# A change to a kernel

A Trainium2 kernel in raw Bass. Each change is traced through the code before it is run; then its result is given, and at the end why.

## The inputs

From the reference program:

~~~python
D_MODEL = 1024
BATCH = 1
SEQ = 256
DEPTH = 1
DEC_BATCH = 8
DEC_SEQ = 1
PAST_LEN = 2048
PAGE_SIZE = 128
N_META = 16
RET_HEADS = 4
RET_DK = 128
RET_DV = 256
RET_QK = RET_HEADS * RET_DK
RET_V = RET_HEADS * RET_DV
CHUNK = 128
LEAD_PAD = (-N_META) % CHUNK
ROPE_BASE = 10000.0
POOL_WINDOWS = (2, 4, 8, 16)
POOL_GROUPS = 4
POOL_GROUP_DIM = D_MODEL // 8
POOL_WIDTH = POOL_GROUPS * POOL_GROUP_DIM
POOL_BUF = max(POOL_WINDOWS) - 1
N_EXPERTS = 32
TOP_K = 4
D_FF = D_MODEL
SWIGLU_LIMIT = 7.0
SWIGLU_ALPHA = 1.702
MOE_BLOCK = 128
EPS = 1e-6
IN_WIDTHS = (RET_QK, RET_QK, RET_V, RET_V, POOL_WIDTH, D_MODEL, D_MODEL)
IN_TOTAL = sum(IN_WIDTHS)
IN_SPLITS = tuple(int(s) for s in np.cumsum(IN_WIDTHS)[:-1])
kernel_name = "gated_retention_pool_moe_step"
_drawn_inputs = setup_inputs
def setup_inputs(seed: int = 0) -> dict:
    key = jax.random.key(seed)
    ks = jax.random.split(key, 24)
    f32 = jnp.float32
    nrm = lambda k, shape, s: jax.random.normal(k, shape, f32) * s
    return {
        "x_prompt": nrm(ks[0], (BATCH, SEQ, D_MODEL), 1.0),
        "x_sample": nrm(ks[1], (DEC_BATCH, DEC_SEQ, D_MODEL), 1.0),
        "state_ret": nrm(ks[2], (DEPTH, DEC_BATCH, RET_HEADS, RET_DK, RET_DV), 0.5),
        "state_pool": nrm(ks[3], (DEPTH, DEC_BATCH, POOL_BUF, POOL_WIDTH), 1.0),
        "meta_tokens": nrm(ks[4], (N_META, D_MODEL), 1.0),
        "norm_mix": 1.0 + nrm(ks[5], (DEPTH, D_MODEL), 0.05),
        "w_in": nrm(ks[6], (DEPTH, D_MODEL, IN_TOTAL), D_MODEL ** -0.5),
        "ret_gn": 1.0 + nrm(ks[7], (DEPTH, RET_V), 0.05),
        "pool_w": nrm(ks[8], (DEPTH, POOL_GROUPS, POOL_GROUP_DIM, POOL_GROUP_DIM), POOL_GROUP_DIM ** -0.5),
        "pool_scale": 1.0 + nrm(ks[9], (DEPTH, POOL_WIDTH), 0.05),
        "w_ret_branch": nrm(ks[10], (DEPTH, RET_V, D_MODEL), RET_V ** -0.5),
        "w_pool_branch": nrm(ks[11], (DEPTH, POOL_WIDTH, D_MODEL), POOL_WIDTH ** -0.5),
        "w_out": nrm(ks[12], (DEPTH, D_MODEL, D_MODEL), D_MODEL ** -0.5),
        "norm_ffn": 1.0 + nrm(ks[13], (DEPTH, D_MODEL), 0.05),
        "w_router": nrm(ks[14], (DEPTH, D_MODEL, N_EXPERTS), D_MODEL ** -0.5),
        "b_router": nrm(ks[15], (DEPTH, N_EXPERTS), 0.01),
        "w_gate_up": nrm(ks[16], (DEPTH, N_EXPERTS, D_MODEL, 2 * D_FF), D_MODEL ** -0.5),
        "b_gate_up": nrm(ks[17], (DEPTH, N_EXPERTS, 2 * D_FF), 0.02),
        "w_down": nrm(ks[18], (DEPTH, N_EXPERTS, D_FF, D_MODEL), D_FF ** -0.5),
        "b_down": nrm(ks[19], (DEPTH, N_EXPERTS, D_MODEL), 0.02),
        "norm_final": 1.0 + nrm(ks[20], (D_MODEL,), 0.05),
    }
def setup_inputs(seed=0):
    import zlib
    import numpy as np
    out = dict(_drawn_inputs(seed))
    spreads = {}
    factors = {'b_gate_up': 5.648, 'b_down': 6.54}
    for name, (base, spread) in spreads.items():
        noise = np.random.default_rng([zlib.crc32(name.encode()), seed]).standard_normal(out[name].shape)
        drawn = base * np.exp(spread * noise) if base else spread * noise
        out[name] = __import__('jax').numpy.asarray(drawn.astype(out[name].dtype))
    for name, factor in factors.items():
        out[name] = (out[name] * factor).astype(out[name].dtype)
    return out
~~~

## The kernel

This version passes the check below. Parts that the changes do not touch are left out, as marked.

~~~python
from contextlib import ExitStack
import numpy as np
import concourse.bass as bass
from concourse import mybir
F32 = mybir.dt.float32
F32R = mybir.dt.float32r
I32 = mybir.dt.int32
U32 = mybir.dt.uint32
ALU = mybir.AluOpType
ACT = mybir.ActivationFunctionType
AX = mybir.AxisListType
P = 128
D = 1024
KD = D // P
NPR, NS, NM = 256, 8, 16
NT = NPR + NS
NA = NT + NM
H, DK, DV = 4, 128, 256
PG = 4
WINDOWS = (2, 4, 8, 16)
PBUF = 15
NE = 32
TOPK = 4
CAP = 64
NPASS = -(-NT // CAP)
NPAIR = NE // 2
ALPHA, LIMIT = 1.702, 7.0
EPS = 1e-6
PAST = 2048
FAR = 4096.0
UNIT = 2048
SLOT = 2 * UNIT
RING = 8
RING_EARLY = 6
KC = KD // 2
HEAD = [(0, "gu", k) for k in range(KC)] + [(1, "gu", k) for k in range(KC)]
DOWN = [(0, "dn", q) for q in range(KC)]
BODY = [(0, "gu", k) for k in range(KC)] + DOWN + [(1, "gu", k) for k in range(KC)]
LAST = HEAD + DOWN + [(1, "dn", q) for q in range(KC)]
PASS = len(HEAD) + (NPAIR - 2) * len(BODY) + len(LAST)
assert PASS % RING == 0 and 2 * len(BODY) % RING == 0 and NPAIR % 2 == 0
ADDS = KD * (NPAIR - 1)
GATHERS = NPAIR + 1
V0, K0, Q0, P0, G0, GA0, GB0 = 0, 8, 12, 16, 20, 28, 36
PROJ = [*range(8, 16), *range(4, 8), *range(0, 4), *range(24, 28), *range(16, 24), *range(28, 36), *range(36, 44)]
N_IN = len(PROJ)
T_POOL, T_YB, T_YA, T_OUT, T_END = 44, 48, 56, 64, 72
AUX_BANKS = {}
AUX_AFTER = {n: [] for n in range(-1, T_END)}
def _aux(after, name, banks):
    AUX_BANKS[name] = banks
    AUX_AFTER[after].append(name)
# ... lines 53 to 71 left out
AUX = [a for n in range(-1, T_END) for a in AUX_AFTER[n]]
AUX_AT = {a: i for i, a in enumerate(AUX)}
def bank_owner(i):
    last = 0
    for j in range(i):
        if set(AUX_BANKS[AUX[j]]) & set(AUX_BANKS[AUX[i]]):
            last = j + 1
    return last
CHUNKS = ([("in", n) for n in range(0, N_IN, 2)] + [("pb", c) for c in range(2)]
          + [("ret", c) for c in range(4)] + [("out", c) for c in range(4)])
MIX_SLOTS = 4
C_PB = N_IN // 2
C_RET, C_OUT = C_PB + 2, C_PB + 6
def last_tile(i):
    kind, c = CHUNKS[i]
    return {"in": c + 1, "pb": T_YB + 4 * c + 3, "ret": T_YA + 2 * c + 1, "out": T_OUT + 2 * c + 1}[kind]
ROOT_AFTER = {21: 0, 23: 1, 34: 2}
CONST = {}
_o = 0
for _n, _w in (("ident", 128), ("eps", 4), ("before", 128), ("ones", 128), ("iota", CAP), ("experts", NE), ("passes", 8),
               ("cos", NA), ("sin", NA), ("mask", H * P), ("q_dec", H * P), ("k_dec", H), ("meta_dec", 1),
               ("of_row", NS)):
    CONST[_n] = (_o, _w)
    _o += _w
N_CONST = _o + (-_o) % 4
EARLY = CONST["before"][0]
N_KEPT = CONST["cos"][0]
def constants():
    c = np.zeros((P, N_CONST), np.float32)
    def put(name, v):
        o, w = CONST[name]
        c[:, o:o + w] = v
# ... lines 104 to 118 left out
    put("mask", np.concatenate(mask, 1))
    put("q_dec", np.concatenate([np.exp((i + 1) * g[h]) for h in range(H)])[None])
    put("k_dec", np.exp((P - 1 - i)[:, None] * g[None]))
    meta, of_row = np.zeros((P, 1), np.float32), np.zeros((P, NS), np.float32)
    for h in range(H):
        meta[32 * h + NS:32 * h + NS + NM, 0] = np.exp((NM - 1 - np.arange(NM, dtype=np.float32)) * g[h])
        of_row[32 * h:32 * h + NS] = np.eye(NS)
    put("meta_dec", meta)
    put("of_row", of_row)
    put("eps", EPS)
    return c
def log_decay():
    return np.log1p(-np.exp2(np.float32(-5.0) - np.arange(H, dtype=np.float32))).astype(np.float32)
CHUNK_DEC = [float(np.exp(np.float32(P) * g)) for g in log_decay()]
STEP_DEC = [float(np.exp(g)) for g in log_decay()]
def build(nc, ins, outs):
    x_prompt, x_sample, state_ret, state_pool, meta = (
        ins[n] for n in ("x_prompt", "x_sample", "state_ret", "state_pool", "meta_tokens"))
    y_prompt, y_sample, ret_prompt, pool_prompt, ret_sample, pool_sample = outs
    with ExitStack() as ctx:
        def sem(name):
            return ctx.enter_context(nc.semaphore(name))
        mixer_only = ExitStack()
        def sb(name, n, dt=F32, where=ctx):
            return where.enter_context(nc.sbuf_tensor(name, [P, n], dt))
        def msb(name, n):
            return sb(name, n, F32, mixer_only)
        ring = sb("ring", RING_EARLY * SLOT)
        def slot(s):
            if s < RING_EARLY:
                return ring[:, s * SLOT:(s + 1) * SLOT]
            return late_ring[:, (s - RING_EARLY) * SLOT:(s - RING_EARLY + 1) * SLOT]
        def unit(u):
            return ring[:, u * UNIT:(u + 1) * UNIT]
        early = [4 * UNIT]
        def in_ring(n):
            o = early[0]
            early[0] += n
            assert early[0] <= 8 * UNIT
            return ring[:, o:o + n]
        state_s = in_ring(4 * H * DV).rearrange("p (s h v) -> p s h v", s=4, h=H)
        k_only = in_ring(2 * DK).rearrange("p (s d) -> p s d", s=2)
        rope_x = in_ring(2 * NA).rearrange("p (s t) -> p s t", s=2)
        rope_y = in_ring(2 * NA).rearrange("p (s t) -> p s t", s=2)
# ... lines 163 to 168 left out
        consts = sb("consts", N_KEPT)
        def const(name):
            o, w = CONST[name]
            return consts[:, o:o + w] if o < N_KEPT else mix_consts[:, o - N_KEPT:o - N_KEPT + w]
        ident, ones = const("ident"), const("ones")
        z_T = sb("z_T", KD * NT).rearrange("p (k t) -> p k t", k=KD)
        y_T = z_T
# ... lines 176 to 200 left out
        mix_consts = msb("mix_consts", N_CONST - N_KEPT)
# ... lines 202 to 222 left out
        ret_s = rs.rearrange("p (s h v) -> p s h v", s=2, h=H)
        sc = msb("sc", 2 * H * P)
        scores = sc.rearrange("p (c h i) -> p c h i", c=2, h=H)
        qd_all = msb("qd", 2 * H * P)
        qd = qd_all.rearrange("p (c h i) -> p c h i", c=2, h=H)
        match = qd_all[:, 0:3 * TOPK * NE].rearrange("p (t j e) -> p t j e", t=3, j=TOPK)
        pool_w = msb("pool_w", PG * P).rearrange("p (g e) -> p g e", g=PG)
        w_router = msb("w_router", KD * NE).rearrange("p (k e) -> p k e", k=KD)
        b_router = msb("b_router", NE)
        squares = qk[:, D:2 * D]
        squares_last, squares_sum = (sc[:, a:a + 3 * P] for a in (0, 3 * P))
        both_squares = sc[:, 0:6 * P]
        mixer_only.close()
        late_ring = sb("late_ring", (RING - RING_EARLY) * SLOT)
        x_T = sb("x_T", KD * P).rearrange("p (k j c) -> p k j c", k=KD, j=2)
        act_T = sb("act_T", 2 * KD * CAP).rearrange("p (j k c) -> p j k c", j=2, k=KD)
        h_raw = sb("h_raw", 2 * D).rearrange("p (j f) -> p j f", j=2)
        hg, hu, hs = (sb(n, KD * CAP).rearrange("p (m c) -> p m c", m=KD) for n in ("hg", "hu", "hs"))
        out_hi, out_lo = sb("out_hi", D, F32R), sb("out_lo", D, F32R)
# ... lines 242 to 254 left out
        psum = ctx.enter_context(nc.psum_tensor("psum", [P, 8, 512], F32))
        def banks(a, n=1):
            return psum[:, a:a + n].rearrange("p b c -> p (b c)")
        def y_tok(t):
            return banks((0, 2, 6)[t], 2)
        Y_HALVES = [(n, t) for n in range(2) for t in (0, 1, 2)]
# ... lines 261 to 272 left out
        tile_done, act_took, dve_took = sem("tile_done"), sem("act_took"), sem("dve_took")
        aux_done, aux_took, roped = sem("aux_done"), sem("aux_took"), sem("roped")
        pooled_ready, k_only_ready, k_meta_ready, few_cleared = (
            sem(n) for n in ("pooled_ready", "k_only_ready", "k_meta_ready", "few_cleared"))
        outer_read, o_s_ready, ret_out = sem("outer_read"), sem("o_s_ready"), sem("ret_out")
        spread_ready, spread_rooted = sem("spread_ready"), sem("spread_rooted")
        zeroed = sem("zeroed")
        y_squared, y_turned, xn_ready, router_ready, totals_done = (
            sem(n) for n in ("y_squared", "y_turned", "xn_ready", "router_ready", "totals_done"))
        squares_summed = sem("squares_summed")
        logits_done, neg_ready, exp_ready, chosen_ready, placed, passes_ready, place_ready = (
            sem(n) for n in ("logits_done", "neg_ready", "exp_ready", "chosen_ready", "placed", "passes_ready",
                             "place_ready"))
        dve_step, act_step, pool_step = sem("dve_step"), sem("act_step"), sem("pool_step")
        used, half_done = sem("used"), sem("half_done")
        one_hot_ready, pair_hot_ready, gated_ready, gathered, x_ready = (
            sem(n) for n in ("one_hot_ready", "pair_hot_ready", "gated_ready", "gathered", "x_ready"))
        raw_ready, hidden_turned, hidden_took, silu_ready, act_ready = (
            sem(n) for n in ("raw_ready", "hidden_turned", "hidden_took", "silu_ready", "act_ready"))
        gate_biased, gate_clipped, up_clipped = sem("gate_biased"), sem("gate_clipped"), sem("up_clipped")
# ... lines 293 to 303 left out
            def __init__(self, eng, s):
                self.eng, self.s, self.n, self.base = eng, s, 0, 0
            def __call__(self, ins):
                self.n += 1
                ins.then_inc(self.s, 1)
                return ins
            def wait(self):
                self.eng.wait_ge(self.s, self.n + self.base)
        def wait_taken(eng, n):
            if n < T_YB:
                eng.wait_ge(act_took, n + 1)
            else:
                eng.wait_ge(dve_took, n - T_YB + 1)
        TILES = ((0, P), (P, P), (2 * P, NS))
        gu_w = ins["w_gate_up"].rearrange("l e (k p i) f -> (l e) p k (i f)", p=P, i=2)
        dn_w = ins["w_down"].rearrange("l e (k p i) f -> (l e) p k (i f)", p=P, i=2)
        def chunk_slot(chunks, c, b=0):
            return (c if chunks is HEAD else len(HEAD) + b * len(BODY) + c) % RING
        def chunk_number(r, chunks, p, c):
            if chunks is HEAD:
                return PASS * r + c
            return PASS * r + len(BODY) * (p - 1) + len(HEAD) + c
        def counts(chunks, n, s, b=0):
            return sum(32 if chunks[c][1] == "dn" else 16 for c in range(n) if chunk_slot(chunks, c, b) == s)
        def chunk_there(r, chunks, p, c, b=0):
            s = chunk_slot(chunks, c, b)
            head, first, second, final = (counts(chunk, len(chunk), s, i) for chunk, i in (
                (HEAD, 0), (BODY, 0), (BODY, 1), (LAST, 0)))
            half = (first + second) // 2
            whole = (head + half * (NPAIR - 2) + final) * r
            if chunks is HEAD:
                return whole + counts(HEAD, c + 1, s)
            return whole + head + half * (p - b - 1) + first * b + counts(chunks, c + 1, s, b)
        def load_chunk(sp, chunks, p, c, b=0):
# ... lines 338 to 349 left out
            else:
                for f in range(2):
                    for i in range(2):
                        o = i * UNIT + f * D
                        src = dn_w[bass.ds(e + i, 1), :, k, f * D:(f + 1) * D].rearrange("a p f -> p (a f)")
                        sp.dma_start(slot(s)[:, o:o + D], src).then_inc(last_in if f else expert_in[s], 16)
        block = ctx.enter_context(nc.Block())
        @block.sync
        def _(sp):
# ... lines 359 to 397 left out
            for i in range(C_PB, len(CHUNKS)):
                mix_chunk(i)
            sp.wait_ge(dve_took, T_OUT - T_YB)
            for s in range(RING_EARLY, RING):
                load_chunk(sp, HEAD, None, s)
# ... lines 403 to 405 left out
            def stream(r, chunks, p, b=0):
                for c in range(len(chunks)):
                    sp.wait_ge(used, chunk_number(r, chunks, p, c) - RING + 1)
                    load_chunk(sp, chunks, p, c, b)
# ... lines 410 to 431 left out
        def _(pool):
# ... lines 433 to 452 left out
            def only_k(b):
                if b >= 2:
                    pool.wait_ge(aux_done, AUX_AT[("outer", b - 2)] + 1)
                nc.gpsimd.tensor_scalar(k_only[:, b % 2], k_few, const("of_row")[:, b:b + 1], None,
                                        ALU.mult).then_inc(k_only_ready, 1)
            pool.wait_ge(consts_in, 32)
            pool.wait_ge(aux_took, AUX_AT[("k", 3)] + 1)
            nc.gpsimd.tensor_scalar(k_meta, k_few, const("meta_dec"), None, ALU.mult).then_inc(k_meta_ready, 1)
            only_k(0)
            only_k(1)
            n = NM + NPR
            for g, w in enumerate(WINDOWS):
                pool.wait_ge(act_took, P0 + g + 1)
                src, lag = p_ext[:, g], 1
                for i in range(g + 1):
# ... lines 468 to 483 left out
            nc.gpsimd.tensor_tensor(w_router, w_router, norm_ffn.rearrange("p (k e) -> p k e", e=1).broadcast_to(
                [P, KD, NE]), ALU.mult).then_inc(router_ready, 1)
            pool.wait_ge(aux_took, AUX_AT[("o", 1)] + 1)
            nc.gpsimd.memset(both_squares, 0.0).then_inc(zeroed, 1)
# ... lines 488 to 512 left out
        def _(pe):
            mm = pe.matmul
            def aux(a):
# ... lines 516 to 561 left out
                elif kind == "o":
                    c = a[1]
                    before = ("s_meta",) if c == 0 else ("s_next", 0)
                    pe.wait_ge(aux_took, max(AUX_AT[("score", c)], AUX_AT[before]) + 1)
                    for h in range(H):
                        o = banks(bank, 2)[:, h * DV:(h + 1) * DV]
                        mm(o, scores[:, c, h], v_tok[:, c, h * DV:(h + 1) * DV], start=True, stop=False)
                        last = mm(o, qd[:, c, h], ret_s[:, c, h], start=False, stop=True)
                elif kind == "ptok":
                    pe.wait_ge(act_took, P0 + PG)
                    for g in range(PG):
                        pe.transpose(banks(bank)[0:PBUF, g * P:(g + 1) * P], p_ext[:, g, NM + NPR - PBUF:], ident)
# ... lines 574 to 587 left out
                    for t in range(2):
                        last = pe.transpose(banks(bank)[:, t * P:(t + 1) * P], normed[:, t, j * P:(j + 1) * P], ident)
                last.then_inc(aux_done, 1)
            def read_state(b):
                pe.wait_ge(aux_took, AUX_AT[("outer", b)] + 1)
                for h in range(H):
                    last = mm(psum[32 * h:32 * h + 32, 3, 0:DV], q_only[:, h, b], state_s[:, b % 4, h], start=b == 0,
                              stop=b == NS - 1)
                last.then_inc(outer_read, 1)
            def add_logits(d):
                pe.wait_ge(dve_took, T_OUT + d - T_YB + 1)
                for t in (0, 2, 1):
                    c0, n = TILES[t]
                    last = mm(psum[0:n, 3, t * NE:(t + 1) * NE], y_T[:, d, c0:c0 + n], w_router[:, d],
                              start=d == 0 and t == 0, stop=False)
                if d == KD - 1:
                    last.then_inc(logits_done, 1)
            def add_squares(of, final):
                for t in range(3):
                    last = mm(psum[:, 3, 3 * NE + t:3 * NE + t + 1], of[:, t * P:(t + 1) * P], ones[:, 0:1], start=False,
                              stop=final and t == 2)
                return last
            pe.wait_ge(ident_in, 16)
            for t in range(3):
                pe.wait_ge(x_in[t], 32 if t == 2 else 16)
                for k in range(KD):
                    last = pe.transpose(psum[:, k, t * P:(t + 1) * P], tok[:, t, k * P:(k + 1) * P], ident)
# ... lines 615 to 617 left out
            pe.wait_ge(kept, 2)
            pe.transpose(psum[:, 1, 0:28], rows[0:28, 0:P], ident[0:28, 0:28]).then_inc(params_turned, 1)
            pe.wait_ge(rstd_ready, 1)
            for t, n in enumerate((P, P, NS + NM)):
                last = mm(psum[:, 0, t * P:t * P + n], rstd[:, t:t + 1].broadcast_to([P, P]), ident[:, 0:n], start=True,
                          stop=True)
            last.then_inc(rstd_turned, 1)
            for n in range(T_END):
                if n >= 3:
                    wait_taken(pe, n - 3)
                o = psum[:, n % 3]
                if n < N_IN:
                    i, width = n // 2, (NA if n < G0 else NT)
                    w = unit(8 + i % MIX_SLOTS).rearrange("p (k n) -> p k n", k=KD)
                    cols = (n % 2) * P
                    x, nk = u_T, KD
                elif n < T_YB:
                    width, nk = NT, 1
                    if n == T_POOL:
                        pe.wait_ge(misc_in, 3 * 16)
                    g = n - T_POOL
                    pe.wait_ge(pooled_ready, g + 1)
                    mm(o[:, 0:NT], pool_w[:, g], pooled[:, g], start=True, stop=True).then_inc(tile_done, 1)
                    continue
                elif n < T_YA:
# ... lines 643 to 645 left out
                    if d == 0:
                        pe.wait_ge(act_took, T_YB)
                else:
                    d = n - (T_YA if n < T_OUT else T_OUT)
# ... lines 650 to 655 left out
                    if n == T_OUT:
                        pe.wait_ge(dve_took, T_OUT - T_YB)
                pe.wait_ge(wmix_in[i % MIX_SLOTS], 16 * (i // MIX_SLOTS + 1))
                if n == 0:
                    pe.wait_ge(rstd_row_ready, 1)
                if n == 1:
                    pe.wait_ge(params_ready, 1)
                    pe.wait_ge(kept, KD)
                for k in range(nk):
                    if n == 0:
                        pe.wait_ge(u_ready, k + 1)
                    last = mm(o[:, 0:width], w[:, k, cols:cols + P], x[:, k, 0:width], start=k == 0, stop=k == nk - 1)
                    if n > T_OUT and k == nk // 2 - 1:
                        if n == T_OUT + 1:
                            pe.wait_ge(router_ready, 1)
                        add_logits(n - T_OUT - 1)
                last.then_inc(tile_done, 1)
                for a in AUX_AFTER[n]:
                    aux(a)
                if 25 <= n < 25 + NS:
                    read_state(n - 25)
            pe.wait_ge(y_squared, KD - 1)
            add_squares(squares_sum, False)
            add_logits(KD - 1)
            pe.wait_ge(y_squared, KD)
            add_squares(squares_last, True).then_inc(squares_summed, 1)
            for t, (c0, n) in enumerate(TILES):
                for d in range(KD):
                    last = pe.transpose(banks((4, 6, 0)[t], 2)[0:n, d * P:(d + 1) * P], y_T[:, d, c0:c0 + n], ident)
                last.then_inc(y_turned, 1)
            def keep_busy(bank, n):
                for i in range(n):
                    mm(psum[:, bank, 0:NT], ident, y_T[:, i], start=True, stop=True)
# ... lines 689 to 692 left out
            mm(psum[:, 2, NE:3 * NE].rearrange("p (t e) -> p t e", t=2), ones, chosen[:, 0:1].broadcast_to([P, 2, NE]),
               start=False, stop=False)
            mm(psum[:, 2, 2 * NE:3 * NE], ones, chosen[:, 1], start=False, stop=True).then_inc(placed, 1)
            keep_busy(3, 1)
            def count_tokens():
                for t in range(3):
                    last = mm(psum[:, 3, 0:NE], ones, chosen[:, t], start=t == 0, stop=t == 2)
                last.then_inc(totals_done, 1)
# ... lines 701 to 720 left out
            def down_rows(s, hidden, q, f, n):
                for j in range(2):
                    w = slot(s)[:, j * UNIT + f * D + n * 512:j * UNIT + f * D + (n + 1) * 512]
                    last = mm(psum[j * CAP:(j + 1) * CAP, 4 + n], hidden[:, j, 2 * q + f], w, start=q == 0 and f == 0,
                              stop=q == KC - 1 and f == 1)
                if q == KC - 1 and f == 1 and n == 0:
                    last.then_inc(down_half, 1)
                return last
            def use_down(r, chunks, p, c, b=0):
                q = chunks[c][2]
                s = chunk_slot(chunks, c, b)
                pe.wait_ge(expert_in[s], chunk_there(r, chunks, p, c, b))
                order = [(f, n) for n in range(2) for f in range(2)] if q == KC - 1 else [(f, n) for f in range(2)
                                                                                          for n in range(2)]
                for f, n in order:
                    last = down_rows(s, act_T, q, f, n)
                last.then_inc(used, 1)
# ... lines 738 to 756 left out
            def turn_hidden(r, p, j):
                for m in range(KD):
                    if m % 4 == 0:
                        pe.wait_ge(raw_ready, 2 * NE * r + 4 * p + 2 * j + 1 + m // 4)
                    f0 = m // 2 * 2 * P + m % 2
                    last = pe.transpose(psum[:, 6 + m // 4, (m % 4) * P:(m % 4 + 1) * P],
                                        h_raw[:, j, f0:f0 - m % 2 + 2 * P:2], ident)
                last.then_inc(hidden_turned, 1)
            def gather(r, g, half, bank):
                if half == 0:
                    pe.wait_ge(one_hot_ready, GATHERS * r + g + 1)
                for k in range(4 * half, 4 * half + 4):
                    d0 = k // 2 * 2 * P + k % 2
                    for t in range(3):
                        last = mm(psum[:, bank + half, (k % 4) * P:(k % 4 + 1) * P],
                                  normed[:, t, d0:d0 - k % 2 + 2 * P:2],
                                  one_hot[:, t].rearrange("p j c -> p (j c)"), start=t == 0, stop=t == 2)
                last.then_inc(gathered, 1)
            def turn_gates(r):
                pe.wait_ge(gates_ready, r + 1)
                for t, (c0, n) in enumerate(TILES):
                    last = pe.transpose(psum[0:NE, 3, c0:c0 + n], gates[0:n, t], ident[0:n, 0:n])
                last.then_inc(gates_turned, 1)
            def turn_gated(r, p, bank):
                pe.wait_ge(gated_ready, NPAIR * r + p + 1)
                for t in range(3):
                    last = pe.transpose(psum[:, bank, t * P:(t + 1) * P], gated[:, t].rearrange("p j c -> p (j c)"), ident)
                last.then_inc(gated_turned, 1)
            def scatter(r, s, tiles, bias=False):
                for d in tiles:
                    if d >= 2:
                        pe.wait_ge(y_added, ADDS * r + KD * s + d)
                    o, c = psum[:, 6 + d % 2, 0:NT], slice(d * P, (d + 1) * P)
                    if bias:
                        mm(o, b_dn[0:NE, c], g_b[0:NE, :], start=True, stop=True).then_inc(scattered, 1)
                    else:
                        mm(o, out_hi[:, c], hot_T[:, :], start=True, stop=False)
                        mm(o, out_lo[:, c], hot_T[:, :], start=False, stop=True).then_inc(scattered, 1)
            def turn_y(t):
                c0, n = TILES[t]
                for d in range(KD):
                    mm(y_tok(t)[0:n, d * P:(d + 1) * P], y_T[:, d, c0:c0 + n], ident, start=d % 4 == 0, stop=False,
                       is_transpose=True)
            def top_up(n, t, hot, final):
                c0, rows_n = TILES[t]
                o, c = y_tok(t)[0:rows_n, n * 512:(n + 1) * 512], slice(n * 512, (n + 1) * 512)
                mm(o, hot[:, c0:c0 + rows_n], out_hi[:, c], start=False, stop=False)
                return mm(o, hot[:, c0:c0 + rows_n], out_lo[:, c], start=False, stop=final)
            def y_back(past):
                pe.wait_ge(y_kept, 3 * past + 3)
                for d in range(KD):
                    if d >= 2:
                        pe.wait_ge(y_restored, KD * past + d - 1)
                    for t, (c0, n) in enumerate(TILES):
                        last = pe.transpose(psum[:, 4 + d % 2, c0:c0 + n], y_rows[t][0:n, d * P:(d + 1) * P], ident[0:n, 0:n])
                    last.then_inc(y_returned, 1)
            def load_passes():
                pe.wait_ge(passes_ready, 1)
                return pe.value_load(passes_i[0:1, 0:1], min_val=1, max_val=NPASS)
# ... lines 816 to 923 left out
            for n, t in Y_HALVES:
                if t == 0:
                    pe.wait_ge(out_split, 2 * NPAIR * passes + n)
                top_up(n, t, hot_last, True).then_inc(y_full, 1)
        @block.scalar
        def _(act_e):
            step = Steps(act_e, act_step)
            A = nc.scalar.activation
# ... lines 932 to 936 left out
            for t in range(3):
                act_e.wait_ge(x_in[t], 32 if t == 2 else 16)
                A(squares, tok[:, t], ACT.Square, accum_out=sumsq[:, t:t + 1]).then_inc(sq_done, 1)
                act_e.wait_ge(sq_done, t + 1)
            act_e.wait_ge(ident_in, 16)
            A(rms, sumsq[:, 0:3], ACT.Sqrt, bias=const("eps")[:, 0:1], scale=1.0 / D).then_inc(rms_done, 1)
            for k in range(KD):
                act_e.wait_ge(x_turned, k + 1)
                nc.scalar.copy(x_kept[:, k], psum[:, k, 0:NA]).then_inc(kept, 1)
            for n in range(T_YB):
                act_e.wait_ge(tile_done, n + 1)
                ps = psum[:, n % 3]
                if n < K0:
                    if n >= 2:
                        act_e.wait_ge(aux_done, AUX_AT[("v", n - 2)] + 1)
                    last = nc.scalar.copy(v_T[:, n % 2], ps[:, 0:NA])
                elif n < P0:
                    j = n - K0
                    if j >= 2:
                        act_e.wait_ge(roped, j - 1)
                    nc.scalar.copy(rope_y[0:64, j % 2], ps[64:128, 0:NA])
                    nc.scalar.copy(rope_y[64:128, j % 2], ps[0:64, 0:NA])
                    last = nc.scalar.copy(rope_x[:, j % 2], ps[:, 0:NA])
                elif n < G0:
                    g = n - P0
                    nc.scalar.copy(p_ext[:, g, 0:NM], ps[:, NT:NA])
                    nc.scalar.copy(p_s[:, g], ps[:, NPR:NT])
                    last = nc.scalar.copy(p_ext[:, g, NM:], ps[:, 0:NPR])
                elif n < GA0:
                    last = A(z_T[:, n - G0], ps[:, 0:NT], ACT.Silu)
                elif n < GB0:
                    if n == GA0:
# ... lines 969 to 976 left out
                    last = A(pooled[:, g], ps[:, 0:NT], ACT.Copy, scale=pool_scale[:, g:g + 1])
                last.then_inc(act_took, 1)
                if n in ROOT_AFTER:
                    i = ROOT_AFTER[n]
                    heads = 1 if i == 2 else H
                    act_e.wait_ge(spread_ready, i + 1)
                    A(spread[:, 0:heads], moments[:, 0:heads, 1], ACT.Sqrt, bias=const("eps")[:, 0:1]).then_inc(
                        spread_rooted, 1)
            A(small[:, 1:2], small[:, 0:1], ACT.Sqrt)
            act_e.wait_ge(squares_summed, 1)
            A(rms, psum[:, 3, 3 * NE:3 * NE + 3], ACT.Sqrt, bias=const("eps")[:, 0:1], scale=1.0 / D).then_inc(rms_done, 1)
            act_e.wait_ge(zeroed, 6)
            act_e.wait_ge(rstd_ready, 2)
            for t, (_, n) in enumerate(TILES):
                act_e.wait_ge(y_turned, t + 1)
                A(normed[0:n, t], banks((4, 6, 0)[t], 2)[0:n], ACT.Copy, scale=rstd[0:n, t:t + 1]).then_inc(xn_ready, 1)
            def exponents():
                act_e.wait_ge(neg_ready, 1)
                for t, (_, n) in enumerate(TILES):
                    A(expd[0:n, t], logits[0:n, t], ACT.Exp, bias=neg_top[0:n, t:t + 1]).then_inc(exp_ready, 1)
                A(sumsq[0:1, 0:1], sumsq[0:1, 0:1], ACT.Silu).then_inc(out_split, 1)
            def take_hidden(r, p, j, last):
                act_e.wait_ge(half_done, NE * r + 2 * p + j + 1)
                nc.scalar.copy(h_raw[:, j, 0:512], psum[:, 2 * j]).then_inc(raw_ready, 1)
                act_e.wait_ge(used, last + 1)
                nc.scalar.copy(h_raw[:, j, 512:D], psum[:, 2 * j + 1]).then_inc(raw_ready, 1)
            def silu(r, p, j):
                act_e.wait_ge(gate_clipped, NE * r + 2 * p + j + 1)
                A(hs[:, :, :], hg[:, :, :], ACT.Silu, scale=ALPHA).then_inc(silu_ready, 1)
            def take_gates(r, p, bank, gate):
                act_e.wait_ge(gated_turned, NPAIR * r + p + 1)
                A(g_T[:, :], psum[:, bank, 0:NT], ACT.Copy, accum_out=gate).then_inc(g_T_ready, 1)
            def take_down(r, p, last, gate):
                act_e.wait_ge(down_half, NPAIR * r + p + 1)
                act_e.wait_ge(g_T_ready, NPAIR * r + p + 1)
                A(out_hi[:, 0:512], psum[:, 4], ACT.Copy, scale=gate).then_inc(out_ready, 1)
                act_e.wait_ge(used, last + 1)
                A(out_hi[:, 512:D], psum[:, 5], ACT.Copy, scale=gate).then_inc(out_ready, 1)
            def load_passes():
                act_e.wait_ge(passes_ready, 1)
                return act_e.value_load(passes_i[0:1, 0:1], min_val=1, max_val=NPASS)
            def one_pass(r, known=None):
                if known is None:
                    exponents()
                act_e.wait_ge(gates_turned, r + 1)
                nc.scalar.copy(g_b[0:NE, :], psum[0:NE, 3, 0:NT]).then_inc(g_b_ready, 1)
                take_hidden(r, 0, 0, chunk_number(r, HEAD, 0, KC - 1))
                silu(r, 0, 0)
# ... lines 1025 to 1047 left out
            with act_e.If(passes > 1):
                with act_e.Fori(0, NPASS - 1) as past:
                    r = past + 1
                    with act_e.If(passes > r):
                        act_e.wait_ge(y_whole, r)
                        for t, (_, n) in enumerate(TILES):
                            nc.scalar.copy(y_rows[t][0:n], y_tok(t)[0:n]).then_inc(y_kept, 1)
                        one_pass(r, passes)
            for i, (n, t) in enumerate(Y_HALVES):
# ... lines 1057 to 1061 left out
            act_e.wait_ge(y_summed, 1)
            A(rms, y_sum, ACT.Sqrt, bias=const("eps")[:, 0:1], scale=1.0 / D).then_inc(y_rms, 1)
            act_e.wait_ge(y_weighted, 4)
            act_e.wait_ge(y_rstd, 1)
# ... lines 1066 to 1071 left out
        def _(dve):
            V = nc.vector
            step = Steps(dve, dve_step)
            def aux(a):
# ... lines 1076 to 1135 left out
                last.then_inc(aux_took, 1)
            def group_norm(i, ps, heads):
                for h in range(heads):
                    step(V.bn_stats(stats[:, h], ps[:, h * DV:(h + 1) * DV]))
# ... lines 1140 to 1154 left out
            dve.wait_ge(rstd_turned, 1)
            V.tensor_copy(rstd_row, psum[:, 0, 0:NA]).then_inc(rstd_row_ready, 1)
            dve.wait_ge(rstd_row_ready, 1)
            for k in range(KD):
                dve.wait_ge(kept, k + 1)
                V.scalar_tensor_tensor(u_T[:, k], x_kept[:, k], norm_mix[:, k:k + 1], rstd_row, ALU.mult,
                                       ALU.mult).then_inc(u_ready, 1)
            for n in range(T_OUT):
                if K0 <= n < P0:
                    j = n - K0
                    dve.wait_ge(act_took, n + 1)
                    if j == 0:
                        dve.wait_ge(consts_in, 32)
                    s = DK ** -0.5 if j < H else 1.0
                    x, y = rope_x[:, j % 2], rope_y[:, j % 2]
                    step(V.scalar_tensor_tensor(x, x, s, const("cos"), ALU.mult, ALU.mult))
                    step(V.scalar_tensor_tensor(y, y, s, const("sin"), ALU.mult, ALU.mult))
                    step.wait()
                    if j < H:
                        V.tensor_tensor(k_T[:, j], x, y, ALU.add).then_inc(roped, 1)
                    else:
                        h = j - H
                        if h == 0:
                            dve.wait_ge(few_cleared, 2)
                        own = q_only[:, h].rearrange("p b c -> p (b c)")[:, 0:33 * NS - 32:33]
                        step(V.tensor_tensor(own, x[:, NPR:NT], y[:, NPR:NT], ALU.add))
# ... lines 1181 to 1183 left out
                elif T_YB <= n < T_YA:
                    d = n - T_YB
                    dve.wait_ge(tile_done, n + 1)
                    dve.wait_ge(act_took, N_IN)
                    V.tensor_tensor(gate_b[:, d], psum[:, n % 3, 0:NT], gate_b[:, d], ALU.mult).then_inc(dve_took, 1)
                elif T_YA <= n:
                    d = n - T_YA
                    dve.wait_ge(tile_done, n + 1)
                    if d == 0:
                        dve.wait_ge(dve_took, T_YA - T_YB)
                    step(V.tensor_tensor(gate_a[:, d], psum[:, n % 3, 0:NT], gate_a[:, d], ALU.mult))
                    step.wait()
                    V.tensor_tensor(gate_a[:, d], gate_a[:, d], gate_b[:, d], ALU.add).then_inc(dve_took, 1)
                for a in AUX_AFTER[n]:
                    aux(a)
# ... lines 1199 to 1201 left out
            for n in range(T_OUT, T_END):
                d = n - T_OUT
                dve.wait_ge(tile_done, n + 1)
                if d == 0:
                    dve.wait_ge(zeroed, 6)
                V.tensor_tensor(y_T[:, d], psum[:, n % 3, 0:NT], x_kept[:, d, 0:NT], ALU.add).then_inc(dve_took, 1)
                dve.wait_ge(dve_took, n - T_YB + 1)
                if 0 < d < KD - 1:
                    step(V.tensor_tensor(squares_last[:, 0:NT], y_T[:, d], y_T[:, d], ALU.mult))
# ... lines 1211 to 1213 left out
                else:
                    V.tensor_tensor((squares_last if d else squares_sum)[:, 0:NT], y_T[:, d], y_T[:, d], ALU.mult).then_inc(y_squared, 1)
            dve.wait_ge(rms_done, 2)
            V.reciprocal(rstd, rms).then_inc(rstd_ready, 1)
            dve.wait_ge(rstd_ready, 2)
            dve.wait_ge(logits_done, 1)
            for t, (_, n) in enumerate(TILES):
                step(V.scalar_tensor_tensor(logits[0:n, t], psum[0:n, 3, t * NE:(t + 1) * NE], rstd[0:n, t:t + 1],
# ... lines 1222 to 1247 left out
            iota = const("iota").rearrange("p (t j c) -> p t j c", t=1, j=1).broadcast_to([P, 3, 2, CAP])
            def same_place(out, c0):
                return V.tensor_tensor(out, iota, place[:, :, bass.ds(c0, 2)].rearrange(
                    "p t (j c) -> p t j c", c=1).broadcast_to([P, 3, 2, CAP]), ALU.is_equal)
            def choose_first():
                V.tensor_tensor(one_hot[:, :, 1], iota[:, :, 0], place[:, :, 1:2].broadcast_to([P, 3, CAP]),
                                ALU.is_equal).then_inc(one_hot_ready, 1)
            def take_x(r, g, bank):
                for half in range(2):
                    k = slice(4 * half, 4 * half + 4)
                    dve.wait_ge(gathered, 2 * GATHERS * r + 2 * g + 1 + half)
                    V.tensor_tensor(x_T[:, k].rearrange("p k j c -> p k (j c)"),
                                    psum[:, bank + half].rearrange("p (k c) -> p k c", k=4),
                                    ffn_pairs[:, k].rearrange("p (k c) -> p k c", c=1).broadcast_to([P, 4, P]),
                                    ALU.mult).then_inc(x_ready, 1)
            def take_last_x(r):
                for half in range(2):
                    k = slice(4 * half, 4 * half + 4)
                    dve.wait_ge(gathered, 2 * GATHERS * r + 2 * NPAIR + 1 + half)
                    V.tensor_tensor(x_T[:, k, 0], psum[:, 2 + half].rearrange("p (k j c) -> p k j c", k=4, j=2)[:, :, 0],
                                    ffn_pairs[:, k].rearrange("p (k c) -> p k c", c=1).broadcast_to([P, 4, CAP]),
                                    ALU.mult).then_inc(x_ready, 1)
            def take_first_x(r):
                for half in range(2):
                    k = slice(4 * half, 4 * half + 4)
                    dve.wait_ge(gathered, 2 * GATHERS * r + 1 + half)
                    V.tensor_tensor(x_T[:, k, 1], psum[:, 4 + half].rearrange("p (k j c) -> p k j c", k=4, j=2)[:, :, 1],
                                    ffn_pairs[:, k].rearrange("p (k c) -> p k c", c=1).broadcast_to([P, 4, CAP]),
                                    ALU.mult).then_inc(x_ready, 1)
# ... lines 1277 to 1286 left out
            step(V.tensor_scalar(beyond, const("passes")[0:1], most, None, ALU.is_lt))
# ... lines 1288 to 1307 left out
            def bias(e, m0):
                return b_gu[:, bass.ds(e, 1), m0:m0 + KD].rearrange("p a (m c) -> p (a m) c", c=1).broadcast_to(
                    [P, KD, CAP])
            def choose(r, g):
                dve.wait_ge(gathered, 2 * GATHERS * r + 2 * g)
                same_place(one_hot, 2 * g).then_inc(one_hot_ready, 1)
            def take_down(r, p, gate):
                for n in range(2):
                    c = slice(n * 512, (n + 1) * 512)
                    dve.wait_ge(out_ready, 2 * NPAIR * r + 2 * p + 1 + n)
                    V.scalar_tensor_tensor(out_lo[:, c], psum[:, 4 + n], gate, out_hi[:, c].bitcast(F32), ALU.mult,
                                           ALU.subtract).then_inc(out_split, 1)
            def take_hot(r, p, hot):
                dve.wait_ge(g_T_ready, NPAIR * r + p + 1)
                V.tensor_scalar(hot[:, :], g_T[:, :], 0.0, None, ALU.is_gt).then_inc(hot_ready, 1)
            def gate_pair(r, p):
                same_place(pair_hot, 2 * p + 1).then_inc(pair_hot_ready, 1)
                dve.wait_ge(pair_hot_ready, NPAIR * r + p + 1)
                V.tensor_tensor(gated, pair_hot, gates_s[:, :, bass.ds(2 * p, 2)].rearrange(
                    "p t (j c) -> p t j c", c=1).broadcast_to([P, 3, 2, CAP]), ALU.mult).then_inc(gated_ready, 1)
            def before_silu(r, p, j):
                e, n = 2 * p + j, NE * r + 2 * p + j
                turned = banks(6, 2).rearrange("p (m s c) -> p m s c", m=KD, s=2)
                dve.wait_ge(hidden_turned, n + 1)
                V.tensor_tensor(hg, turned[:, :, 0], bias(e, 0), ALU.add).then_inc(gate_biased, 1)
                V.tensor_tensor(hu, turned[:, :, 1], bias(e, KD), ALU.add).then_inc(hidden_took, 1)
                dve.wait_ge(gate_biased, n + 1)
                V.tensor_scalar(hg, hg, LIMIT, None, ALU.min).then_inc(gate_clipped, 1)
                dve.wait_ge(hidden_took, n + 1)
                V.tensor_scalar(hu, hu, LIMIT, -LIMIT, ALU.min, ALU.max).then_inc(up_clipped, 1)
            def after_silu(r, p, j, hidden):
                n = NE * r + 2 * p + j
                dve.wait_ge(up_clipped, n + 1)
                dve.wait_ge(silu_ready, n + 1)
                V.scalar_tensor_tensor(hidden[:, j], hu, 1.0, hs, ALU.add, ALU.mult).then_inc(act_ready, 1)
            def add_scattered(r, n):
                for d in range(KD):
                    dve.wait_ge(scattered, ADDS * r + KD * n + d + 1)
                    V.tensor_tensor(y_T[:, d], y_T[:, d], psum[:, 6 + d % 2, 0:NT], ALU.add).then_inc(y_added, 1)
            def load_passes():
                dve.wait_ge(passes_ready, 1)
                return dve.value_load(passes_i[0:1, 0:1], min_val=1, max_val=NPASS)
# ... lines 1350 to 1418 left out
_INS = ["x_prompt", "x_sample", "state_ret", "state_pool", "meta_tokens", "norm_mix", "w_in", "ret_gn", "pool_w",
        "pool_scale", "w_ret_branch", "w_pool_branch", "w_out", "norm_ffn", "w_router", "b_router", "w_gate_up",
        "b_gate_up", "w_down", "b_down", "norm_final"]
_OUTS = [(1, NPR, D), (NS, 1, D), (1, 1, H, DK, DV), (1, 1, PBUF, PG * P), (1, NS, H, DK, DV), (1, NS, PBUF, PG * P)]
def kernel(**inputs):
    import numpy as _np
    import concourse.bacc as _bacc
    from concourse.bass_utils import run_bass_kernel_spmd as _run
    nc = _bacc.Bacc("TRN2", target_bir_lowering=False, num_devices=1)
    arrays = {f"in_{n}": _np.ascontiguousarray(inputs[n]) for n in _INS}
    arrays["in_consts"] = constants()
    ins = {n[3:]: nc.dram_tensor(n, a.shape, F32, kind="ExternalInput").ap() for n, a in arrays.items()}
    outs = [nc.dram_tensor(f"out_{i}", s, F32, kind="ExternalOutput").ap() for i, s in enumerate(_OUTS)]
    build(nc, ins, outs)
    r = _run(nc, [arrays], core_ids=[0])
    return tuple(r.results[0][f"out_{i}"] for i in range(len(_OUTS)))
~~~

## The check

Each version is built for the chip and then run in the instruction-level simulator with its race detector on. The run must end, and the outputs must be finite and agree with the reference within bounds. A version can fail by a data race, a semaphore race, a deadlock, NaN or inf, wrong values, a read of memory that it has not written, or a refusal by the build. The simulator fills memory that was never written with NaN and refuses most reads of bytes that still belong to an earlier tile.

## Change 1, to the kernel above

~~~diff
--- before.py
+++ after.py
@@ -90,7 +90,7 @@
 _o = 0
 for _n, _w in (("ident", 128), ("eps", 4), ("before", 128), ("ones", 128), ("iota", CAP), ("experts", NE), ("passes", 8),
                ("cos", NA), ("sin", NA), ("mask", H * P), ("q_dec", H * P), ("k_dec", H), ("meta_dec", 1),
-               ("of_row", NS)):
+               ("of_row", NS), ("fold", NE)):
     CONST[_n] = (_o, _w)
     _o += _w
 N_CONST = _o + (-_o) % 4
@@ -125,6 +125,7 @@
         of_row[32 * h:32 * h + NS] = np.eye(NS)
     put("meta_dec", meta)
     put("of_row", of_row)
+    put("fold", np.tile(np.eye(NE), (P // NE, 1)))
     put("eps", EPS)
     return c
 def log_decay():
@@ -229,6 +230,7 @@
         pool_w = msb("pool_w", PG * P).rearrange("p (g e) -> p g e", g=PG)
         w_router = msb("w_router", KD * NE).rearrange("p (k e) -> p k e", k=KD)
         b_router = msb("b_router", NE)
+        logit_parts = msb("logit_parts", NT)
         squares = qk[:, D:2 * D]
         squares_last, squares_sum = (sc[:, a:a + 3 * P] for a in (0, 3 * P))
         both_squares = sc[:, 0:6 * P]
@@ -280,6 +282,7 @@
         y_squared, y_turned, xn_ready, router_ready, totals_done = (
             sem(n) for n in ("y_squared", "y_turned", "xn_ready", "router_ready", "totals_done"))
         squares_summed = sem("squares_summed")
+        parts_done, parts_took = sem("parts_done"), sem("parts_took")
         logits_done, neg_ready, exp_ready, chosen_ready, placed, passes_ready, place_ready = (
             sem(n) for n in ("logits_done", "neg_ready", "exp_ready", "chosen_ready", "placed", "passes_ready",
                              "place_ready"))
@@ -594,14 +597,26 @@
                     last = mm(psum[32 * h:32 * h + 32, 3, 0:DV], q_only[:, h, b], state_s[:, b % 4, h], start=b == 0,
                               stop=b == NS - 1)
                 last.then_inc(outer_read, 1)
-            def add_logits(d):
+            def add_parts(blocks):
+                pe.wait_ge(dve_took, T_OUT + blocks[-1] - T_YB + 1)
+                for d in blocks:
+                    g = d % 4
+                    last = mm(psum[NE * g:NE * (g + 1), 7, 0:NT], w_router[:, d], y_T[:, d], start=d < 4,
+                              stop=d >= 3)
+                return last
+            def fold_parts():
+                pe.wait_ge(parts_took, 1)
+                for t in (0, 2, 1):
+                    c0, n = TILES[t]
+                    mm(psum[0:n, 3, t * NE:(t + 1) * NE], logit_parts[:, c0:c0 + n], const("fold"), start=t == 0, stop=False)
+            def add_last_logits():
+                d = KD - 1
                 pe.wait_ge(dve_took, T_OUT + d - T_YB + 1)
                 for t in (0, 2, 1):
                     c0, n = TILES[t]
-                    last = mm(psum[0:n, 3, t * NE:(t + 1) * NE], y_T[:, d, c0:c0 + n], w_router[:, d],
-                              start=d == 0 and t == 0, stop=False)
-                if d == KD - 1:
-                    last.then_inc(logits_done, 1)
+                    last = mm(psum[0:n, 3, t * NE:(t + 1) * NE], y_T[:, d, c0:c0 + n], w_router[:, d], start=False,
+                              stop=False)
+                last.then_inc(logits_done, 1)
             def add_squares(of, final):
                 for t in range(3):
                     last = mm(psum[:, 3, 3 * NE + t:3 * NE + t + 1], of[:, t * P:(t + 1) * P], ones[:, 0:1], start=False,
@@ -627,7 +642,7 @@
                     wait_taken(pe, n - 3)
                 o = psum[:, n % 3]
                 if n < N_IN:
-                    i, width = n // 2, (NA if n < G0 else NT)
+                    i, width = n // 2, (NA if n < Q0 or P0 <= n < G0 else NT)
                     w = unit(8 + i % MIX_SLOTS).rearrange("p (k n) -> p k n", k=KD)
                     cols = (n % 2) * P
                     x, nk = u_T, KD
@@ -665,18 +680,20 @@
                     if n == 0:
                         pe.wait_ge(u_ready, k + 1)
                     last = mm(o[:, 0:width], w[:, k, cols:cols + P], x[:, k, 0:width], start=k == 0, stop=k == nk - 1)
-                    if n > T_OUT and k == nk // 2 - 1:
-                        if n == T_OUT + 1:
-                            pe.wait_ge(router_ready, 1)
-                        add_logits(n - T_OUT - 1)
+                    if n == T_OUT + 4 and k == nk // 2 - 1:
+                        pe.wait_ge(router_ready, 1)
+                        add_parts((0, 1, 2, 3))
+                    if n == T_OUT + 7 and k == nk // 2 - 1:
+                        add_parts((4, 5, 6)).then_inc(parts_done, 1)
                 last.then_inc(tile_done, 1)
                 for a in AUX_AFTER[n]:
                     aux(a)
                 if 25 <= n < 25 + NS:
                     read_state(n - 25)
+            fold_parts()
             pe.wait_ge(y_squared, KD - 1)
             add_squares(squares_sum, False)
-            add_logits(KD - 1)
+            add_last_logits()
             pe.wait_ge(y_squared, KD)
             add_squares(squares_last, True).then_inc(squares_summed, 1)
             for t, (c0, n) in enumerate(TILES):
@@ -954,9 +971,10 @@
                     j = n - K0
                     if j >= 2:
                         act_e.wait_ge(roped, j - 1)
-                    nc.scalar.copy(rope_y[0:64, j % 2], ps[64:128, 0:NA])
-                    nc.scalar.copy(rope_y[64:128, j % 2], ps[0:64, 0:NA])
-                    last = nc.scalar.copy(rope_x[:, j % 2], ps[:, 0:NA])
+                    w = NA if n < Q0 else NT
+                    nc.scalar.copy(rope_y[0:64, j % 2, 0:w], ps[64:128, 0:w])
+                    nc.scalar.copy(rope_y[64:128, j % 2, 0:w], ps[0:64, 0:w])
+                    last = nc.scalar.copy(rope_x[:, j % 2, 0:w], ps[:, 0:w])
                 elif n < G0:
                     g = n - P0
                     nc.scalar.copy(p_ext[:, g, 0:NM], ps[:, NT:NA])
@@ -983,6 +1001,8 @@
                     A(spread[:, 0:heads], moments[:, 0:heads, 1], ACT.Sqrt, bias=const("eps")[:, 0:1]).then_inc(
                         spread_rooted, 1)
             A(small[:, 1:2], small[:, 0:1], ACT.Sqrt)
+            act_e.wait_ge(parts_done, 1)
+            nc.scalar.copy(logit_parts[:, :], psum[:, 7, 0:NT]).then_inc(parts_took, 1)
             act_e.wait_ge(squares_summed, 1)
             A(rms, psum[:, 3, 3 * NE:3 * NE + 3], ACT.Sqrt, bias=const("eps")[:, 0:1], scale=1.0 / D).then_inc(rms_done, 1)
             act_e.wait_ge(zeroed, 6)
@@ -1166,9 +1186,10 @@
                     if j == 0:
                         dve.wait_ge(consts_in, 32)
                     s = DK ** -0.5 if j < H else 1.0
-                    x, y = rope_x[:, j % 2], rope_y[:, j % 2]
-                    step(V.scalar_tensor_tensor(x, x, s, const("cos"), ALU.mult, ALU.mult))
-                    step(V.scalar_tensor_tensor(y, y, s, const("sin"), ALU.mult, ALU.mult))
+                    w = NA if j < H else NT
+                    x, y = rope_x[:, j % 2, 0:w], rope_y[:, j % 2, 0:w]
+                    step(V.scalar_tensor_tensor(x, x, s, const("cos")[:, 0:w], ALU.mult, ALU.mult))
+                    step(V.scalar_tensor_tensor(y, y, s, const("sin")[:, 0:w], ALU.mult, ALU.mult))
                     step.wait()
                     if j < H:
                         V.tensor_tensor(k_T[:, j], x, y, ALU.add).then_inc(roped, 1)
~~~

### Trace

1. The hunks in order.
 - `CONST` gains `("fold", NE)`, the last entry, and `constants()` fills it with four stacked 32x32 identities.
 - `logit_parts = msb("logit_parts", NT)` adds 264 fp32 per partition to the mixer-only stack.
 - Semaphores `parts_done` and `parts_took` are new.
 - `add_logits` becomes `add_parts` (bank 7, four 32-partition quadrants), `fold_parts` (bank 3) and `add_last_logits` (bank 3).
 - The Q tiles (n 12 to 15) narrow from NA=280 to NT=264 columns.
 - The PE tile loop calls `add_parts` at T_OUT+4 and T_OUT+7, and `fold_parts()` follows the loop.
 - ACT's rope copies narrow for Q, and ACT gains a copy of bank 7 into `logit_parts`.
 - DVE's rope products narrow for Q.

2. Arithmetic of the constants. The widths before `cos` are 128+4+128+128+64+32+8 = 492, so `N_KEPT` = 492. After it come 280+280+512+512+4+1+8 = 1597, so `fold` sits at 492+1597 = 2089 with width 32. `N_CONST` becomes 2121 padded to 2124. The tile is `np.tile(np.eye(32), (4, 1))`, 128x32, which fits the `put`. By `consts[:, o:o + w] if o < N_KEPT else mix_consts[...]`, `fold` resolves to `mix_consts` columns 1597 to 1628. It is therefore mixer-only memory, unlike `ident` and `ones`.

3. Values of the partial logits. `add_parts((0,1,2,3))` writes quadrants 0 to 3 with start=True; d=3 also has stop=True. `add_parts((4,5,6))` adds to quadrants 0, 1 and 2 with start=False, stop=True. Quadrant 3 holds d=3 alone. Does a start in one quadrant erase another's bits? The Trainium skill's PSUM page limits the clear to the bank and the quadrants that the matmul writes, so the four groups are independent. M=32 and N=264 fit one bank, and each output starts at a quadrant boundary.

4. Folding. Output [token, e] is the sum over p of `logit_parts[p, token] * fold[p, e]`, with p = 32g+e, so it adds the four quadrants. t=0 goes first with start=True and M=128, clearing all of bank 3's quadrants; t=2 and t=1 then use disjoint columns. `add_last_logits` adds d=7, and the squares columns still follow the start. The result is correct provided that `fold` still holds its constants.

5. Waits. At n=68 the call waits for tile 67's DVE add, whose `tile_done` came earlier on PE. At n=71 it waits for tile 70. ACT leaves its T_YB loop, waits `parts_done` 1, copies, and increments `parts_took`; PE waits for that before folding. No cycle appears. `router_ready` is still waited for before the first read of `w_router`. Each new semaphore has one increment and one waiter.

6. Bank 7 and its neighbours. ACT's read of bank 7 ends before `fold_parts` passes, so the later transposes into banks 6 and 7 come after it. Between `parts_done` and the fold PE writes only the tile bank n%3, plus any aux, whose banks are left out. Earlier aux reads by DVE precede its T_OUT adds in the FIFO that `dve_took` reports. `AUX_BANKS` is left out, so a still-live aux use of bank 7 cannot be settled fully.

7. Rope narrowing. For n=8, j=0, w=280 and `k_T` gets all columns. For n=12, j=4, w=264: ACT writes 0:264, DVE multiplies by `cos[:, 0:264]`, and `own` uses 256:264. The stale columns 264:280 are outside the new x and y views, so the left-out lines 1181 to 1183 cannot reach them through x or y. P tiles 16 to 19 keep 280, which `ps[:, NT:NA]` needs. This closes.

8. Lifetime of `fold`. Can the bytes of `mix_consts` be overwritten before PE reads them? `mixer_only.close()` is followed at once by `late_ring = sb("late_ring", (RING - RING_EARLY) * SLOT)`, 8192 fp32 from the bottom of the released mixer region. SP does `sp.wait_ge(dve_took, T_OUT - T_YB)`, which is 16, then `for s in range(RING_EARLY, RING): load_chunk(sp, HEAD, None, s)`. Slots 6 and 7 are thus filled as soon as the T_YA tiles are taken, before any output tile need finish.

9. The other side: `fold_parts` runs after the loop to T_END, after `parts_took`, so after tile 71. In the passing code the constants above `N_KEPT` (`cos`, `sin`, `mask`, `q_dec`, `k_dec`, `meta_dec`, `of_row`) serve the retention phase; those whose uses are printed finish before T_OUT. `fold` is the first one read after the refill begins. Nothing printed makes SP wait for `parts_took` or `logits_done` before slots 6 and 7.

10. Does `mix_consts` lie within those 8192 columns? Its `msb` line precedes the printed `sc`, `qd`, `pool_w`, `w_router` and `b_router`, which are live late and sit above. If it is the first mixer buffer, `fold` is at 1597 to 1628, inside slot 6 (0 to 4095), which takes chunk 6, `(1, "gu", 2)`, 4096 wide. Lines 176 to 200 are left out; only about 6600 or more columns of mixer buffers there would move `fold` out of the ring. The layout, with early-dead data low and late-live data high, points to overlap.

11. Space. Growth is 296 fp32, 1184 bytes, within the mixer overlay. The full total cannot be formed.

12. Weighing. The logic, flags, waits and rope widths hold. The one serious place is the PE read of `fold` against the SP weight load into `late_ring`, which no printed wait orders. The race detector would meet it as a data race before the wrong logits are compared. The forecast is a data race, with the hidden allocation order as the remaining doubt.

Verdict before the run: it fails with a data race (chance of passing: 17 in 100).

### Result

The version failed with a data race.

~~~text
RaceCondition: Single-core race (core 0)
READ(mix_consts) without proper synchronization with prior op WRITE(late_ring) that updates expert_in7 to 16, but this READ only waited on expert_in7 >= 0. The prior op is SDMA packets on HWDGE queue of SP (qSPDynamicHW) engines 0,1,2,3,4,5,6,7,8,9,10,11,12,13,14,15 (#43 on engine 0).
Prior Instruction I-131 :  SP DMACopy out=[dt.float32@late_ring_set+4096:[[8192, 128], [1, 4096]]] in=[dt.float32@in_w_gate_up_set+3670016:[[4096, 128], [1, 4096]]] queue=qSPDynamicHW mode=Copy oob_is_err=True cce_op=AluOpType.bypass single_packet=False ant_dge_precooked=True  update:S[expert_in7]+=16
Current Instruction I-1939 :  PE Matmult wait:S[parts_took]>=1 out=[dt.float32@psum_set+1536:[[4096, 128], [1, 32]]] in=[dt.float32@mix_consts_set+1597:[[1632, 128], [1, 32]], dt.float32@logit_parts_set:[[264, 128], [1, 128]]] start_tensor_calc=True stop_tensor_calc=False tile_size=(128, 128) tile_position=(0, 0) 
~~~

## Trying a fix

Steps 8 to 10 found this: PE I-1939 reads `mix_consts` at 1597, `fold`, unordered with SP I-131, which raises `expert_in7`. The write starts at `late_ring` 4096, slot 7, where step 10 guessed slot 6. Listing `fold` before `cos` puts it in permanent `consts`.

~~~diff
--- before.py
+++ after.py
@@ -90,6 +90,6 @@
 _o = 0
 for _n, _w in (("ident", 128), ("eps", 4), ("before", 128), ("ones", 128), ("iota", CAP), ("experts", NE), ("passes", 8),
-               ("cos", NA), ("sin", NA), ("mask", H * P), ("q_dec", H * P), ("k_dec", H), ("meta_dec", 1),
-               ("of_row", NS), ("fold", NE)):
+               ("fold", NE), ("cos", NA), ("sin", NA), ("mask", H * P), ("q_dec", H * P), ("k_dec", H), ("meta_dec", 1),
+               ("of_row", NS)):
     CONST[_n] = (_o, _w)
     _o += _w
~~~

`fold` moves to 492, `N_KEPT` becomes 524 and `mix_consts` returns to 1600 columns, so the older mixer buffers regain their former offsets against `late_ring`. The constant then shares the lifetime of `ones`. `consts` costs 32 more permanent columns, 128 bytes per partition, and the full total is hidden. `logit_parts`, above the late-read `b_router`, and a live aux use of bank 7 remain lesser doubts. Chance of passing: 80 in 100.

The patched version passed the check.

The run bears out that moving `fold` to `consts` removes the reported overlap, and the larger `consts` fits; the patched version was not run on a chip. The patch cures the fault and gives up 32 permanent columns, while the early refill stays. The other place to mend is SP's refill, by a wait for the fold. "the late-read `b_router`" is a guess, since its read is left out.

## Why change 1 failed

The rule, from the message, is that a read overlapping a DMA write must be ordered with it. Before the change, the printed uses of mixer-only constants ended ahead of the output tiles.

On a chip too the code lets gate-up weights land before the fold and spoil the logits (not run). By the skill's DMA page completion means landed data, so a PE wait on that load would make the fold read weights.

The trace in hindsight. The first forecast, of a data race, was right, and so was the forecast that the patched version would pass. Steps 8 and 9 decided it: the refill starts at `dve_took` 16, while `fold` is read after tile 71. Step 10's placement, made under an "if", does not hold, "inside slot 6 (0 to 4095), which takes chunk 6, `(1, "gu", 2)`": the message shows slot 7. Its source offset 3670016 is 2097152 + 3×524288, which is `(1, "gu", 3)`. So `mix_consts` is not the first buffer at the overlay's bottom. The step also counts `pool_w` among the buffers that are live late, but its only printed read is in tiles 44 to 47, before the refill. That step guessed over left-out allocation lines; its doubt whether `fold` lies in the ring at all is settled by the message. The width 1632 in the message confirms step 2's 2124 − 492. Step 6's doubt over aux use of bank 7 rested on left-out `AUX_BANKS`; the patched version keeps those lines and passed in the simulator.

To carry over. When a constant is appended to a packed table that is split by lifetime, work out which buffer its offset falls in, and check that its last read is ordered before any write that reuses those bytes.
